# Two-layer model: gated recurrence, convolutional FFN, latent attention, pooling, layer norm

A Trainium2 kernel in Tile, and a series of changes to it. Each change is traced through the code, then its result is given.

The kernel is a list of chunks; each body runs its matmuls on the tensor engine, weights are loaded three chunks ahead and cut one ahead, and posted closures finish earlier chunks, mostly on the vector, scalar and GpSimd engines. Most fp32 matmul operands are split into a float32r high and low part, and `three` lists the three products that `products` sums in PSUM. SBUF holds 35 shared 4 KiB `U` slots, four 16 KiB `H` slots and the small `cp` pool; PSUM holds four two-bank `ps` slots. Query, key, gate and residual tiles are spilled to DRAM and read back inside `attention`, which is traced twice, once per branch of a runtime test on whether position blocks are in order. Dependencies tracked per tile order the engines and the DMAs.

## The kernel

This version passes the check below.

~~~python
import math
from contextlib import ExitStack
import numpy as np
import concourse.bass as bass
import concourse.tile as tile
from concourse import mybir
from concourse._compat import with_exitstack
F32 = mybir.dt.float32
F32R = mybir.dt.float32r
BF16 = mybir.dt.bfloat16
I32 = mybir.dt.int32
AF = mybir.ActivationFunctionType
ALU = mybir.AluOpType
ADD, SUB, MUL, MAX = ALU.add, ALU.subtract, ALU.mult, ALU.max
PSUM = bass.MemoryType.PSUM
DRAM = bass.MemoryType.DRAM
P = 128
S = 1024
D = 1024
NT = 8
NU = 35
LEAD = 3
WARM = 18
RMS_EPS = 1e-6
LN_EPS = 1e-5
RG_C = 8.0
ALPHA = 2.0 ** 0.25
QK_SCALE = 192.0 ** -0.5
N_CST = 160
def shape_constants():
    c = np.zeros((P, N_CST), np.float32)
    c[:, 0:P] = np.eye(P, dtype=np.float32)
    f = (np.float64(10000.0) ** (-(np.arange(32) / 32))).astype(np.float32)
    c[:, P] = np.tile(f, 4)
    c[:, 130:146] = 1.0 / np.arange(1, 17, dtype=np.float32)
    return c
def turn_parts(e):
    x = (2.0 ** e / (2 * math.pi)) % 1.0
    parts = []
    for s in (12, 24, 36):
        q = round(x * 2.0 ** s) / 2.0 ** s
        parts.append(q)
        x -= q
    return parts
@with_exitstack
def kernel_body(ctx: ExitStack, tc: tile.TileContext, I, out):
    nc = tc.nc
    V, A, G, PE, SY = nc.vector, nc.scalar, nc.gpsimd, nc.tensor, nc.sync
    up = ctx.enter_context(tc.tile_pool(name="up", bufs=1))
    cp = ctx.enter_context(tc.tile_pool(name="cp", bufs=1))
    pp = ctx.enter_context(tc.tile_pool(name="pp", bufs=1, space=PSUM))
    dp = ctx.enter_context(tc.tile_pool(name="dp", bufs=1, space=DRAM))
    count = [0]
    def U(nm, dt=F32, shape=(P, 1024)):
        count[0] += 1
        return up.tile(list(shape), dt, name=f"{nm}_{count[0]}", tag="U", bufs=NU)
    def HT(nm, dt=F32R):
        count[0] += 1
        return up.tile([P, 8, 512], dt, name=f"{nm}_{count[0]}", tag="H", bufs=4)
    def PS(nm):
        count[0] += 1
        return pp.tile([P, 1024], F32, name=f"{nm}_{count[0]}", tag="ps", bufs=4)
    def small(nm, w, bufs=1, dt=F32):
        count[0] += 1
        return cp.tile([P, w], dt, name=f"{nm}_{count[0]}", tag=nm, bufs=bufs)
    def f(ap):
        return ap.bitcast(F32)
    def split(src, nm, shape=(P, 1024), E=V):
        hi = U(nm + "h", F32R, shape)
        lo = U(nm + "l", F32R, shape)
        A.copy(hi, src)
        E.tensor_tensor(lo, src, f(hi), SUB)
        return hi, lo
    def products(ps, terms, first=True, last=True):
        n = len(terms)
        for j, (l, r) in enumerate(terms):
            PE.matmul(ps, lhsT=l, rhs=r, start=(first and j == 0), stop=(last and j == n - 1))
    def three(l, r, li, ri):
        return [(l[0][li], r[0][ri]), (l[0][li], r[1][ri]), (l[1][li], r[0][ri])]
    cst = cp.tile([P, N_CST], F32, name="cst")
    ident = cst[:, 0:P]
    freq = cst[:, P:P + 1]
    ones = cp.tile([P, P], F32, name="ones")
    ones_r = cp.tile([P, P], F32R, name="ones_r")
    eps = cp.tile([P, 4], F32, name="eps")
    vec = cp.tile([P, 96], F32, name="vec")
    fvec = cp.tile([P, 144], F32, name="fvec")
    sp8 = cp.tile([P, 8], F32, name="sp8")
    nsp8 = cp.tile([P, 8], F32, name="nsp8")
    X = []
    for t in range(NT):
        X.append(U(f"x{t}"))
    def g_bcast(ap, nm):
        t = U(nm)
        SY.dma_start(t, ap.partition_broadcast(P))
        return t
    A.dma_start(cst, I["cst"])
    V.memset(ones, 1.0)
    V.tensor_copy(ones_r, ones)
    V.memset(eps[:, 0:1], RMS_EPS)
    V.memset(eps[:, 1:2], LN_EPS)
    V.memset(eps[:, 3:4], -20.0 * math.log(2.0))
    A.activation(eps[:, 2:3], eps[:, 0:1], AF.Sqrt)
    rows = U("rows", F32, (P, 8, P))
    def vec_load():
        r_lru = I["lru_conv_w"][0].rearrange("j (c p) -> (j c) p", p=P)
        SY.dma_start(rows[0:32, 0, :], r_lru)
        for j, nm in enumerate(("lru_conv_b", "lru_ba", "lru_bx", "lru_lambda")):
            dst, src = rows[32 + 8 * j:40 + 8 * j, 0, :], I[nm][0].rearrange("(c p) -> c p", p=P)
            if nm == "lru_bx":
                SY.dma_start(dst[:, 0:64], src[:, 64:128])
                SY.dma_start(dst[:, 64:128], src[:, 0:64])
            else:
                SY.dma_start(dst, src)
        SY.dma_start(rows[64:76, 0, :], I["sc_conv_w"][0].rearrange("j (c p) -> (j c) p", p=P))
        SY.dma_start(rows[76:80, 0, :], I["q_norm_g_2"].rearrange("(c p) -> c p", p=P))
        SY.dma_start(rows[80:82, 0, :], I["kv_norm_g_2"].rearrange("(c p) -> c p", p=P))
        SY.dma_start(rows[82:86, 0, :], I["pool_scale_2"].rearrange("(c p) -> c p", p=P))
        r_ffn = I["ffn_conv_w"][0].rearrange("j (c p) -> (j c) p", p=P)
        SY.dma_start(rows[0:72, 1, :], r_ffn[0:72, :])
        SY.dma_start(rows[0:72, 2, :], r_ffn[72:144, :])
    def vec_setup():
        ps = PS("vecps")
        PE.transpose(ps[:, 0:86], rows[0:86, 0, :], ident[0:86, 0:86])
        PE.transpose(ps[:, 128:200], rows[0:72, 1, :], ident[0:72, 0:72])
        PE.transpose(ps[:, 256:328], rows[0:72, 2, :], ident[0:72, 0:72])
        A.copy(vec[:, 0:86], ps[:, 0:86])
        A.copy(fvec[:, 0:72], ps[:, 128:200])
        A.copy(fvec[:, 72:144], ps[:, 256:328])
        lam = vec[:, 56:64]
        t = [small(f"spt{j}", 8) for j in range(5)]
        V.tensor_scalar(t[0], lam, -1.0, None, MUL)
        V.tensor_tensor(t[1], lam, t[0], MAX)
        A.activation(t[2], t[1], AF.Exp, scale=-1.0)
        V.tensor_scalar(t[1], t[2], 2.0, None, ADD)
        V.reciprocal(t[3], t[1])
        V.tensor_tensor(t[2], t[2], t[3], MUL)
        V.tensor_tensor(t[3], t[2], t[2], MUL)
        V.tensor_scalar(t[4], t[3], 1.0 / 15.0, None, MUL)
        for d in (13.0, 11.0, 9.0, 7.0, 5.0, 3.0):
            V.scalar_tensor_tensor(t[4], t[4], 1.0 / d, t[3], ADD, MUL)
        V.scalar_tensor_tensor(t[4], t[4], 1.0, t[2], ADD, MUL)
        V.tensor_scalar(t[4], t[4], 2.0, None, MUL)
        V.scalar_tensor_tensor(t[4], t[0], 0.0, t[4], MAX, ADD)
        V.tensor_scalar(sp8, t[4], RG_C, None, MUL)
        V.tensor_scalar(nsp8, t[4], -RG_C, None, MUL)
    def lw(j, c):
        k = j * 8 + c
        return vec[:, k:k + 1]
    def vcol(k):
        return vec[:, k:k + 1]
    def fw(j, fi):
        k = j * 48 + fi
        return fvec[:, k:k + 1]
    due = {}
    step = [0]
    def post(delay, fn, front=False):
        due.setdefault(step[0] + delay, []).append(fn)
        if front:
            fronts.append(fn)
    soon, fronts = [], []
    def post_soon(fn):
        if soon:
            soon[-1].insert(0, fn)
        else:
            post(1, fn)
    class Chunk:
        def __init__(self, load, cut, body):
            self.load, self.cut, self.body = load, cut, body
    def w_cols(ap, c0, nm):
        st = {}
        def load():
            st["raw"] = U(nm, F32, (P, 8, P))
            SY.dma_start(st["raw"], ap[:, c0:c0 + P].rearrange("(k p) c -> p k c", p=P))
        def cut():
            st["w"] = split(st.pop("raw"), nm, (P, 8, P))
        return st, load, cut
    def w_rows(ap, r0s, nm):
        st = {}
        def load():
            st["raw"] = []
            for r0 in r0s:
                t = U(nm)
                SY.dma_start(t, ap[r0:r0 + P, :])
                st["raw"].append(t)
        def cut():
            st["w"] = [split(t, nm) for t in st.pop("raw")]
        return st, load, cut
    H = [[None, None], [None, None]]
    def mm_cols(ps, w, n, k0=0, k1=8, c0=0, c1=512):
        terms = []
        for k in range(k0, k1):
            terms += three(w, (H[0][n], H[1][n]), (slice(None), k, slice(None)), (slice(None), k, slice(c0, c1)))
        products(ps[:, n * 512 + c0:n * 512 + c1], terms, k0 == 0, k1 == 8)
    def col_chunk(ap, c0, nm, after, load=None):
        st, ld, cut = w_cols(ap, c0, nm)
        if load is not None:
            ld = lambda: load(st)
        def body(items):
            for it in items:
                it()
            ps = PS(nm)
            mm_cols(ps, st["w"], 0)
            mm_cols(ps, st["w"], 1)
            after(ps)
        ch = Chunk(ld, cut, body)
        ch.st, ch.after, ch.nm = st, after, nm
        return ch
    def mm_rows(ps, y, w, t, halves=(0, 1)):
        terms = [[], []]
        for n in halves:
            li = (slice(None), slice(t * P, (t + 1) * P))
            ri = (slice(None), slice(n * 512, (n + 1) * 512))
            for e in range(len(y)):
                terms[n] += three(y[e], w[e], li, ri)
            products(ps[:, n * 512:(n + 1) * 512], terms[n])
    def add_x(t, ps):
        V.tensor_tensor(X[t], X[t], ps, ADD)
    def row_chunk(ap, r0s, nm, get_y, take):
        st, ld, cut = w_rows(ap, r0s, nm)
        def body(items):
            y = get_y()
            todo = sorted(items, key=lambda it: it not in fronts)
            soon.append(todo)
            for t in range(NT):
                ps = PS(nm)
                mm_rows(ps, y, st["w"], t)
                take(t, ps)
                if todo:
                    todo.pop(0)()
            while todo:
                todo.pop(0)()
            soon.pop()
        ch = Chunk(ld, cut, body)
        ch.st, ch.get_y, ch.nm = st, get_y, nm
        return ch
    def rsqrt_col(v, out, tmp):
        A.activation(tmp[:, 0:1], v, AF.Sqrt)
        newton(v, out, tmp)
    def newton(v, out, tmp):
        V.reciprocal(out, tmp[:, 0:1])
        V.tensor_tensor(tmp[:, 1:2], out, v, MUL)
        V.scalar_tensor_tensor(tmp[:, 1:2], tmp[:, 1:2], -0.5, out, MUL, MUL)
        V.scalar_tensor_tensor(out, tmp[:, 1:2], 1.5, out, ADD, MUL)
    class Norm:
        def __init__(self, gB, inplace):
            self.gB, self.inplace, self.st = gB, inplace, {}
            for a in range(2):
                for n in range(2):
                    H[a][n] = HT(f"H{a}{n}")
        def a(self, t):
            xn = U("xn")
            ss = small("ss", 4, 4)
            self.st[t] = (xn, ss)
            A.activation(xn, X[t], AF.Square, accum_out=ss[:, 0:1])
            root = A.activation(ss[:, 1:2], ss[:, 0:1], AF.Sqrt, scale=1.0 / D, bias=eps[:, 0:1])
            V.reciprocal(ss[:, 2:3], ss[:, 1:2])
            return root
        def b(self, t):
            self.b1(t, G)
            self.b2(t)
        def b1(self, t, N):
            ss = self.st[t][1]
            inv, tmp, v = ss[:, 2:3], ss[:, 3:4], ss[:, 0:1]
            N.tensor_scalar(v, v, 1.0 / D, RMS_EPS, MUL, ADD)
            N.tensor_tensor(tmp, inv, v, MUL)
            N.tensor_tensor(tmp, tmp, inv, MUL)
            N.tensor_scalar(tmp, tmp, -0.5, 1.5, MUL, ADD)
            N.tensor_tensor(inv, tmp, inv, MUL)
        def b2(self, t):
            xn, ss = self.st[t]
            dst = X[t] if self.inplace else xn
            V.scalar_tensor_tensor(dst, X[t], ss[:, 2:3], self.gB, MUL, MUL)
            self.st[t] = dst
        def T(self, t):
            self.T1(t)
            self.T2(t)
        def T1(self, t):
            src = self.st[t]
            ps = self.st[t] = PS("T")
            for k in range(8):
                PE.transpose(ps[:, k * P:(k + 1) * P], src[:, k * P:(k + 1) * P], ident)
        def T2(self, t):
            v = self.st.pop(t).rearrange("p (k t) -> p k t", k=8)
            sl = (slice(None), slice(None), slice((t % 4) * P, (t % 4 + 1) * P))
            A.copy(H[0][t // 4][sl], v)
            V.tensor_tensor(H[1][t // 4][sl], v, f(H[0][t // 4][sl]), SUB)
    def transition(tile_t, norm, first, second):
        for t in range(NT):
            tile_t(t)
            norm.a(t)
            if t >= 1:
                norm.b(t - 1)
            if t >= 3:
                norm.T(t - 3)
        norm.b(7)
        norm.T(5)
        pa, pb = PS(first.nm), PS(second.nm)
        mm_cols(pa, first.st["w"], 0)
        norm.T(6)
        mm_cols(pb, second.st["w"], 0, 0, 4)
        norm.T(7)
        mm_cols(pb, second.st["w"], 0, 4, 8)
        for c0 in (0, 256):
            mm_cols(pa, first.st["w"], 1, c0=c0, c1=c0 + 256)
            mm_cols(pb, second.st["w"], 1, c0=c0, c1=c0 + 256)
        first.after(pa)
        second.after(pb)
    def joined(row, gname, inplace, first, second):
        g = {}
        def load():
            row.load()
            first.load()
            second.load()
            g["B"] = g_bcast(gname, "gB")
        def cut():
            row.cut()
            first.cut()
            second.cut()
        def body(items):
            todo = list(items)
            for it in todo:
                it()
            y = row.get_y()
            def tile_t(t):
                ps = PS(row.nm)
                mm_rows(ps, y, row.st["w"], t)
                add_x(t, ps)
            transition(tile_t, Norm(g["B"], inplace), first, second)
        return Chunk(load, cut, body)
    w_in = I["w_in"][0]
    w_out = I["w_out"][0]
    Y = {}
    xc_t, ge_t, gwt = {}, {}, {}
    LOW, HIGH = slice(0, 64), slice(64, 128)
    def gate_weights_load():
        t = gwt["raw"] = U("gates", F32, (P, 8, P))
        for nm, cols in (("lru_wa", (LOW, HIGH)), ("lru_wx", (HIGH, LOW))):
            w = I[nm][0].rearrange("(c two) i j -> two i c j", two=2)
            for rows_, half, col in zip((LOW, HIGH), (0, 1), cols):
                SY.dma_start(t[rows_, :, col], w[half])
    def stacked(src, rows_, nm, shape, twice):
        other = HIGH if rows_ == LOW else LOW
        hi = U(nm + "h", F32R, shape)
        lo = U(nm + "l", F32R, shape) if twice else hi
        A.copy(hi[rows_], src[rows_])
        V.tensor_tensor(lo[other], src[rows_], f(hi[rows_]), SUB)
        if not twice:
            return hi
        A.copy(hi[other], src[rows_])
        V.tensor_tensor(lo[rows_], src[rows_], f(hi[rows_]), SUB)
        return hi, lo
    def gate_weights_cut():
        t = gwt.pop("raw")
        gwt["w"] = [stacked(t, r, "gates", (P, 8, P), True) for r in (LOW, HIGH)]
    def lru_conv(c, ps):
        xc = U("xc")
        A.activation(xc, ps, AF.Identity, bias=vcol(32 + c), scale=lw(3, c))
        for j in range(1, 4):
            V.scalar_tensor_tensor(xc[:, j:], ps[:, :S - j], lw(3 - j, c), xc[:, j:], MUL, ADD)
        xc_t[c] = xc, [stacked(xc, r, "xc", (P, 1024), False) for r in (LOW, HIGH)]
    def lru_gates(c):
        xc, xs = xc_t[c]
        pa, pb = PS("pa"), PS("pb")
        for ps, w, x in zip((pa, pb), gwt["w"], xs):
            for n in range(2):
                ns = slice(n * 512, (n + 1) * 512)
                products(ps[:, ns], [(part[:, c, :], x[:, ns]) for part in w])
        xc_t[c] = xc
        post_soon(lambda: lru_1(c, pa, pb))
    def lru_1(c, pa, pb):
        r, i = U("r"), U("i")
        A.activation(r[LOW], pa[LOW], AF.Sigmoid, bias=vcol(40 + c)[LOW])
        A.activation(i[LOW], pa[HIGH], AF.Sigmoid, bias=vcol(48 + c)[HIGH])
        A.activation(r[HIGH], pb[HIGH], AF.Sigmoid, bias=vcol(40 + c)[HIGH])
        A.activation(i[HIGH], pb[LOW], AF.Sigmoid, bias=vcol(48 + c)[LOW])
        a, b = U("a"), U("b")
        A.activation(b, r, AF.Tanh, scale=sp8[:, c:c + 1])
        A.activation(a, r, AF.Exp, scale=nsp8[:, c:c + 1])
        A.activation(r, a, AF.Square)
        G.tensor_tensor(i, i, xc_t.pop(c), MUL)
        V.scalar_tensor_tensor(b, r, 1.0, b, ADD, MUL)
        post(1, lambda: lru_2(c, a, b, i))
    def lru_2(c, a, b, i):
        A.activation(b, b, AF.Sqrt)
        V.tensor_tensor(b, b, i, MUL)
        V.tensor_tensor_scan(i, a, b, 0.0, MUL, ADD)
        G.tensor_tensor(i, i, ge_t.pop(c), MUL)
        Y[c] = split(i, f"y{c}")
    def x_chunk(c):
        def after(ps):
            post(1, lambda: lru_conv(c, ps), True)
            post(3, lambda: lru_gates(c))
        return col_chunk(w_in, c * P, f"wx{c}", after)
    def g_chunk(c):
        def gelu(ps):
            ge = U("ge")
            A.activation(ge, ps, AF.Gelu_apprx_tanh)
            ge_t[c] = ge
        return col_chunk(w_in, 1024 + c * P, f"wg{c}", lambda ps: post(1, lambda: gelu(ps)))
    sc_t = {}
    def sc_c_chunk(c):
        def ev(ps):
            t = U("scc")
            A.copy(t, ps)
            sc_t[c] = t
        return col_chunk(w_in, 2560 + c * P, f"wc{c}", lambda ps: post(1, lambda: ev(ps)))
    def sc_x_chunk(c):
        def ev(ps):
            v = sc_t[c]
            V.tensor_tensor(v, v, ps, MUL)
            o = U("sco")
            A.activation(o, v, AF.Copy, scale=vcol(64 + 2 * 4 + c))
            for j in range(1, 3):
                V.scalar_tensor_tensor(o[:, j:], v[:, :S - j], vcol(64 + (2 - j) * 4 + c), o[:, j:], MUL, ADD)
            sc_t[c] = o
        return col_chunk(w_in, 3072 + c * P, f"ws{c}", lambda ps: post(1, lambda: ev(ps)))
    def sc_b_chunk(c):
        def ev(ps):
            o = sc_t.pop(c)
            V.tensor_tensor(o, o, ps, MUL)
            Y[8 + c] = split(o, f"y{8 + c}")
        return col_chunk(w_in, 2048 + c * P, f"wb{c}", lambda ps: post(1, lambda: ev(ps)))
    def o_chunk(j):
        return row_chunk(w_out, [2 * j * P, (2 * j + 1) * P], f"wo{j}",
                         lambda: [Y.pop(2 * j), Y.pop(2 * j + 1)], add_x)
    w_up = I["w_up"][0]
    w_down = I["w_down"][0]
    NF = 24
    ff_t, GY = {}, {}
    def ff_chunk(fi, up_half):
        base = NF if up_half else 0
        def conv(ps):
            o = U("ffc")
            A.activation(o, ps, AF.Copy, scale=fw(2, base + fi))
            for j in range(1, 3):
                V.scalar_tensor_tensor(o[:, j:], ps[:, :S - j], fw(2 - j, base + fi), o[:, j:], MUL, ADD)
            if not up_half:
                A.activation(o, o, AF.Gelu_apprx_tanh)
                ff_t[fi] = o
            else:
                g = ff_t.pop(fi)
                V.tensor_tensor(o, o, g, MUL)
                GY[fi] = split(o, f"gy{fi}")
        return col_chunk(w_up, (base + fi) * P, f"wf{base + fi}", lambda ps: post(1, lambda: conv(ps)))
    def d_chunk(j):
        return row_chunk(w_down, [2 * j * P, (2 * j + 1) * P], f"wd{j}",
                         lambda: [GY.pop(2 * j), GY.pop(2 * j + 1)], add_x)
    chunks = []
    x0, g0 = x_chunk(0), g_chunk(0)
    start_t = {}
    def start_load():
        def x_load(t):
            SY.dma_start(X[t], I["x"][0, t * P:(t + 1) * P, :])
        x_load(0)
        x_load(1)
        start_t["g"] = g_bcast(I["norm1_g"][0, :], "g1")
        x_load(2)
        x_load(3)
        x0.load()
        g0.load()
        for t in range(4, NT):
            x_load(t)
        vec_load()
        gate_weights_load()
    def start_body(items):
        with tc.manual_schedule():
            warm = PS("warm")
            for _ in range(WARM):
                PE.matmul(warm[:, 0:P], lhsT=ones, rhs=ones, start=True, stop=True)
            norm = Norm(start_t["g"], False)
            pa, pb = PS(x0.nm), PS(g0.nm)
            for t in range(2):
                norm.a(t)
                norm.b1(t, V)
                norm.b2(t)
                norm.T1(t)
            norm.a(2)
            norm.b1(2, G)
            norm.T2(0)
            norm.a(3)
            norm.b1(3, G)
            norm.b2(2)
            norm.T1(2)
            norm.T2(1)
            norm.b2(3)
            norm.T1(3)
            x0.cut()
            norm.T2(2)
            mm_cols(pa, x0.st["w"], 0, c0=0, c1=256)
            norm.T2(3)
            norm.a(4)
            norm.b1(4, G)
            g0.cut()
            norm.a(5)
            norm.b1(5, G)
            mm_cols(pa, x0.st["w"], 0, c0=256, c1=512)
            norm.b2(4)
            norm.T1(4)
            norm.a(6)
            norm.b1(6, G)
            mm_cols(pb, g0.st["w"], 0, 0, 3)
            norm.b2(5)
            norm.T2(4)
            norm.T1(5)
            norm.a(7)
            norm.b1(7, G)
            mm_cols(pb, g0.st["w"], 0, 3, 6)
            norm.b2(6)
            norm.T2(5)
            norm.T1(6)
            mm_cols(pb, g0.st["w"], 0, 6, 8)
            norm.b2(7)
            norm.T2(6)
            norm.T1(7)
            norm.T2(7)
            chunks[1].cut()
        mm_cols(pa, x0.st["w"], 1, c0=0, c1=256)
        mm_cols(pb, g0.st["w"], 1, c0=0, c1=256)
        mm_cols(pa, x0.st["w"], 1, c0=256, c1=512)
        mm_cols(pb, g0.st["w"], 1, c0=256, c1=512)
        x0.after(pa)
        g0.after(pb)
    chunks.append(Chunk(start_load, lambda: None, start_body))
    order = "X1 G1 C0 X2 X3 G3 G2 S0 X4 G4 B0 O0 C1 X5 G5 S1 X6 G6 B1 O1 X7 G7 C2 O2 S2 B2 O3 O4 C3 S3 B3"
    kinds = {"X": x_chunk, "G": g_chunk, "C": sc_c_chunk, "S": sc_x_chunk, "B": sc_b_chunk, "O": o_chunk}
    for w in order.split():
        chunks.append(kinds[w[0]](int(w[1:])))
    chunks.append(joined(o_chunk(5), I["norm2_g"][0, :], False, ff_chunk(0, False), ff_chunk(0, True)))
    for fi in range(1, NF):
        chunks.append(ff_chunk(fi, False))
        chunks.append(ff_chunk(fi, True))
        if fi >= 2 and fi % 2 == 0 and fi < NF - 2:
            chunks.append(d_chunk(fi // 2 - 1))
    chunks.append(d_chunk(NF // 2 - 2))
    last_d = d_chunk(NF // 2 - 1)
    w_in2 = I["w_in_2"]
    w_out2 = I["w_out_2"]
    YB, pl_t, pw_t, PL = {}, {}, {}, {}
    R_d = [dp.tile([P, D], F32, name=f"R{t}") for t in range(NT)]
    def pool_weights():
        t = U("pw", F32, (P, 4, P))
        SY.dma_start(t, I["pool_w_2"].rearrange("g c d -> c g d"))
        post(2, lambda: pw_t.update(w=split(t, "pw", (P, 4, P))))
    def u_chunk(g):
        def ev(ps):
            u, s = U("u"), U("us")
            A.copy(u, ps)
            src, w = u, 1
            o = s
            for lvl in range(g + 1):
                A.copy(o[:, 0:w], src[:, 0:w])
                V.tensor_tensor(o[:, w:], src[:, w:], src[:, :S - w], ADD)
                w *= 2
                if lvl < g:
                    src, o = o, (U("us2") if lvl == 0 else src)
                    if o is u:
                        raise AssertionError
            V.tensor_tensor(o[:, 0:w], o[:, 0:w], cst[:, 130:130 + w], MUL)
            V.tensor_scalar(o[:, w:], o[:, w:], 1.0 / w, None, MUL)
            V.tensor_tensor(o, o, u, SUB)
            PL[g] = split(o, "pool")
        return col_chunk(w_in2, 1344 + g * P, f"wu{g}", lambda ps: post(1, lambda: ev(ps)))
    def gb_chunk(g):
        def ev(ps):
            t = U("sgb")
            A.activation(t, ps, AF.Silu)
            pl_t[g] = t
        def mix():
            ps = PS("pm")
            cx = (slice(None), g, slice(None))
            pl = PL.pop(g)
            for n in range(2):
                ri = (slice(None), slice(n * 512, (n + 1) * 512))
                products(ps[:, n * 512:(n + 1) * 512], three(pw_t["w"], pl, cx, ri))
            post(1, lambda: fin(ps))
        def fin(ps):
            t = pl_t.pop(g)
            V.scalar_tensor_tensor(t, ps, vcol(82 + g), t, MUL, MUL)
            YB[g] = split(t, f"yb{g}")
        def after(ps):
            post(1, lambda: ev(ps))
            post(2, mix)
        return col_chunk(w_in2, 1856 + g * P, f"wgb{g}", after)
    def ob_chunk(j):
        def take(t, ps):
            if j == 0:
                V.scalar_tensor_tensor(X[t], X[t], ALPHA, ps, MUL, ADD)
            else:
                add_x(t, ps)
                G.dma_start(R_d[t], X[t])
                if t == NT - 1:
                    X.clear()
        return row_chunk(w_out2, [512 + 2 * j * P, 512 + (2 * j + 1) * P], f"wob{j}",
                         lambda: [YB.pop(2 * j), YB.pop(2 * j + 1)], take)
    rot = {}
    def angles():
        pos = I["positions_2"]
        pi = U("posi", I32, (P, 256))
        for q in range(4):
            SY.dma_start(pi[32 * q:32 * q + 32, :], pos[0, q * 256:(q + 1) * 256].partition_broadcast(32))
        w = U("angw", F32, (P, 4, 256))
        w2 = U("angw2", F32, (P, 4, 256))
        post(1, lambda: angles_2(pi, w, w2))
    def angles_2(pi, w, w2):
        ang, c, n, acc = (w[:, j, :] for j in range(4))
        q1, q2, fin, _ = (w2[:, j, :] for j in range(4))
        MAGIC = 1.5 * 2.0 ** 23
        V.tensor_copy(ang, pi)
        V.tensor_scalar(ang, ang, freq, None, MUL)
        first = True
        for e in (19, 7, -5):
            m = MAGIC * 2.0 ** e
            V.tensor_scalar(c, ang, m, None, ADD)
            V.tensor_scalar(c, c, m, None, SUB)
            V.tensor_tensor(ang, ang, c, SUB)
            V.tensor_scalar(n, c, 2.0 ** -e, None, MUL)
            ka, kb, kc = turn_parts(e)
            V.tensor_scalar(q1, n, ka, None, MUL)
            V.tensor_scalar(q2, q1, MAGIC, None, ADD)
            V.tensor_scalar(q2, q2, MAGIC, None, SUB)
            V.tensor_tensor(q1, q1, q2, SUB)
            V.scalar_tensor_tensor(q1, n, kb, q1, MUL, ADD)
            V.scalar_tensor_tensor(q1, n, kc, q1, MUL, ADD)
            if first:
                V.tensor_copy(acc, q1)
            else:
                V.tensor_tensor(acc, acc, q1, ADD)
            first = False
        V.scalar_tensor_tensor(acc, ang, 1.0 / (2 * math.pi), acc, MUL, ADD)
        V.tensor_scalar(q2, acc, MAGIC, None, ADD)
        V.tensor_scalar(q2, q2, MAGIC, None, SUB)
        V.tensor_tensor(acc, acc, q2, SUB)
        V.tensor_scalar(n, acc, 0.25, None, ADD)
        V.tensor_scalar(q2, n, MAGIC, None, ADD)
        V.tensor_scalar(q2, q2, MAGIC, None, SUB)
        V.tensor_tensor(n, n, q2, SUB)
        TP = 2 * math.pi * (1 - 2.0 ** -22)
        A.activation(q1, acc, AF.Sin, scale=TP)
        A.activation(c, n, AF.Sin, scale=TP)
        V.tensor_scalar(fin, q1, -1.0, None, MUL)
        cd = dp.tile([32, S], F32, name="cos_d")
        sd = dp.tile([32, S], F32, name="sin_d")
        nd = dp.tile([32, S], F32, name="nsin_d")
        for q in range(4):
            sl = slice(32 * q, 32 * q + 32)
            G.dma_start(cd[:, q * 256:(q + 1) * 256], c[sl, :])
            G.dma_start(sd[:, q * 256:(q + 1) * 256], q1[sl, :])
            G.dma_start(nd[:, q * 256:(q + 1) * 256], fin[sl, :])
        def reload():
            C, Sg = U("cosT"), U("sinT")
            for b in range(4):
                SY.dma_start(C[32 * b:32 * b + 32, :], cd)
                SY.dma_start(Sg[32 * b:32 * b + 32, :], nd if b % 2 == 0 else sd)
            rot["C"], rot["S"] = C, Sg
        post(1, reload)
    def rotate(ps, nm):
        a, b = U(nm + "a"), U(nm + "b")
        A.copy(a, ps)
        for r in range(4):
            o = r ^ 1
            G.dma_start(b[32 * r:32 * r + 32, :], a[32 * o:32 * o + 32, :])
        return a, b
    def rotate_2(a, b):
        V.tensor_tensor(a, a, rot["C"], MUL)
        V.tensor_tensor(b, b, rot["S"], MUL)
        V.tensor_tensor(a, a, b, ADD)
        return a
    LQ, LKV, KR, GA = {}, {}, {}, {}
    GA_d = [dp.tile([P, S], F32, name=f"GA{h}") for h in range(4)]
    def low_chunk(store, j, c0, nm, last):
        def ev(ps):
            t = U(nm)
            A.copy(t, ps)
            store[j] = t
            if last is not None:
                last()
        return col_chunk(w_in2, c0, f"{nm}{j}", lambda ps: post(1, lambda: ev(ps)))
    def low_norm(store, n, gk, width, nm):
        acc = U("lsq")
        A.activation(acc, store[0], AF.Square)
        for j in range(1, n):
            sq = U("lsq")
            A.activation(sq, store[j], AF.Square)
            V.tensor_tensor(acc, acc, sq, ADD)
        parts = split(acc, nm)
        def sums():
            ps = PS("lss")
            for h in range(2):
                hs = slice(h * 512, (h + 1) * 512)
                products(ps[:, hs], [(ones_r, x[:, hs]) for x in parts])
            post(1, lambda: fin(ps))
        def fin(ps):
            v, s, y = acc, U("lsd"), U("linv")
            V.tensor_scalar(v, ps, 1.0 / width, RMS_EPS, MUL, ADD)
            A.activation(s, v, AF.Ln, scale=2.0 ** -40)
            A.activation(y, s, AF.Exp, scale=-0.5, bias=eps[:, 3:4])
            V.tensor_tensor(s, y, v, MUL)
            V.scalar_tensor_tensor(s, s, -0.5, y, MUL, MUL)
            V.scalar_tensor_tensor(y, s, 1.5, y, ADD, MUL)
            for j in range(n):
                t = store[j]
                V.scalar_tensor_tensor(t, t, vcol(gk + j), y, MUL, MUL)
                store[j] = split(t, nm)
        post(1, sums)
    def kr_chunk():
        def load(st):
            raw = U("wkr", F32, (P, 8, P))
            src = w_in2[:, 768:832].rearrange("(k p) c -> p k c", p=P)
            SY.dma_start(raw[:, :, 0:64], src)
            SY.dma_start(raw[:, :, 64:128], src)
            st["raw"] = raw
        def ev(ps):
            a, b = rotate(ps, "kr")
            def fin():
                KR["w"] = split(rotate_2(a, b), "kk")
            post(1, fin)
        return col_chunk(w_in2, 768, "wkr", lambda ps: post(1, lambda: ev(ps)), load=load)
    def ga_chunk(h):
        def ev(ps):
            t = U(f"ga{h}")
            A.activation(t, ps, AF.Silu)
            G.dma_start(GA_d[h], t)
        return col_chunk(w_in2, 832 + h * P, f"wga{h}", lambda ps: post(1, lambda: ev(ps)))
    hooks = {}
    hooks[id(chunks[-8])] = [angles]
    chunks.append(joined(last_d, I["final_g"], True, u_chunk(0), gb_chunk(0)))
    hooks[id(chunks[-1])] = [pool_weights]
    def xq_chunk(j):
        return low_chunk(LQ, j, j * P, "xq", (lambda: low_norm(LQ, 4, 76, 512.0, "lq")) if j == 3 else None)
    def xkv_chunk(j):
        return low_chunk(LKV, j, 512 + j * P, "xkv",
                         (lambda: low_norm(LKV, 2, 80, 256.0, "lkv")) if j == 1 else None)
    QN_d, KN_d = ([[dp.tile([P, S], F32, name=f"{nm}{h}_{j}") for j in range(2)] for h in range(4)] for nm in ("QN", "KN"))
    QT_d = [dp.tile([P, S], F32, name=f"QT{h}") for h in range(4)]
    QN, QT, KN, WQ, VV = {}, {}, {}, {}, []
    w_uq = I["w_uq_2"].rearrange("(k p) c -> p k c", p=P)
    w_ukv = I["w_ukv_2"]
    def q_rope_chunk(p):
        st = {}
        def load():
            raw = U("wqr", F32, (P, 4, P))
            for j in range(2):
                c0 = (2 * p + j) * 192 + 128
                SY.dma_start(raw[:, :, 64 * j:64 * j + 64], w_uq[:, :, c0:c0 + 64])
            st["raw"] = raw
        def cut():
            st["w"] = split(st.pop("raw"), "wqr", (P, 4, P))
        def body(items):
            for it in items:
                it()
            ps = PS("qr")
            for n in range(2):
                terms = []
                for k in range(4):
                    terms += three(st["w"], LQ[k], (slice(None), k), (slice(None), slice(n * 512, (n + 1) * 512)))
                products(ps[:, n * 512:(n + 1) * 512], terms)
            a, b = rotate(ps, "qr")
            post(1, lambda: q_rope_fin(a, b, p))
        return Chunk(load, cut, body)
    def q_rope_fin(a, b, p):
        hi, lo = split(rotate_2(a, b), "qr")
        for j, rows_ in enumerate((LOW, HIGH)):
            SY.dma_start(QT_d[2 * p + j][LOW], f(hi)[rows_])
            SY.dma_start(QT_d[2 * p + j][HIGH], f(lo)[rows_])
    def q_nope_chunk(p):
        st = {}
        def load():
            raw = U("wqn", F32, (P, 2, 4, P))
            for j in range(2):
                h = 2 * p + j
                SY.dma_start(raw[:, j], w_uq[:, :, h * 192:h * 192 + 128])
            st["raw"] = raw
        def cut():
            st["w"] = split(st.pop("raw"), "wqn", (P, 2, 4, P))
        def body(items):
            for it in items:
                it()
            for j in range(2):
                ps = PS("qn")
                for n in range(2):
                    terms = []
                    for k in range(4):
                        terms += three(st["w"], LQ[k], (slice(None), j, k), (slice(None), slice(n * 512, (n + 1) * 512)))
                    products(ps[:, n * 512:(n + 1) * 512], terms)
                spill(QN_d[2 * p + j], split(ps, "qn"))
            if p == 1:
                LQ.clear()
        return Chunk(load, cut, body)
    def kv_chunk():
        st = {}
        def load():
            st["raw"] = []
            for k in range(2):
                t = U("wkv")
                SY.dma_start(t, w_ukv[k * P:(k + 1) * P, :])
                st["raw"].append(t)
        def cut():
            st["w"] = [split(t, "wkv") for t in st.pop("raw")]
        def body(items):
            for it in items:
                it()
            w = st["w"]
            def kn(h):
                ps = PS("kn")
                for n in range(2):
                    terms = []
                    for k in range(2):
                        terms += three(w[k], LKV[k], (slice(None), slice(h * 256, h * 256 + 128)),
                                       (slice(None), slice(n * 512, (n + 1) * 512)))
                    products(ps[:, n * 512:(n + 1) * 512], terms)
                spill(KN_d[h], split(ps, "kn"))
            VV.extend([HT("Vh"), HT("Vl")])
            for t2 in range(4):
                kn(t2)
                ps = PS("v")
                for j in range(2):
                    t = 2 * t2 + j
                    terms = []
                    for k in range(2):
                        wv = [x.rearrange("p (h two d) -> p h two d", h=4, two=2)[:, :, 1, :] for x in w[k]]
                        li = (slice(None), slice(t * P, (t + 1) * P))
                        terms += three(LKV[k], wv, li, (slice(None),) * 3)
                    products(ps[:, j * 512:(j + 1) * 512], terms)
                v = ps.rearrange("p (t c) -> p t c", t=2)
                sl = (slice(None), slice(2 * t2, 2 * t2 + 2), slice(None))
                A.copy(VV[0][sl], v)
                V.tensor_tensor(VV[1][sl], v, f(VV[0][sl]), SUB)
            rv = nc.values_load(in_order, min_val=0, max_val=1, skip_runtime_bounds_check_because="it is the result of a comparison")
            with tc.If(rv != 0) as ordered:
                attention(True)
            with ordered.Else():
                attention(False)
        return Chunk(load, cut, body)
    kinds = {"U": u_chunk, "G": gb_chunk, "O": ob_chunk, "Q": xq_chunk, "K": xkv_chunk, "R": lambda j: kr_chunk(),
             "A": ga_chunk, "r": q_rope_chunk, "n": q_nope_chunk, "V": lambda j: kv_chunk()}
    for w in "U1 G1 U2 G2 U3 O0 G3 K0 K1 R0 Q0 Q1 Q2 Q3 O1 A0 A1 r0 n0 r1 n1 A2 A3 V0".split():
        chunks.append(kinds[w[0]](int(w[1:])))
        if w == "A2":
            hooks[id(chunks[-1])] = [lambda: masks_make()]
    def spill(dst, parts):
        for d, t in zip(dst, parts):
            SY.dma_start(d, f(t))
    masks = []
    in_order = cp.tile([1, 1], I32, name="in_order")
    def masks_make():
        pos = I["positions_2"]
        hk, lk = U("hk"), U("lk")
        pk = U("pk", I32)
        SY.dma_start(pk, pos[0, :].partition_broadcast(P))
        qm = U("qm", I32, (P, 16))
        pq, qi = qm[:, 0:8], qm[:, 8:16]
        SY.dma_start(pq, pos[0, :].rearrange("(i p) -> p i", p=P))
        qf = U("qf", F32, (P, 16))
        hq, lq = qf[:, 0:8], qf[:, 8:16]
        rounded = U("order")[0:1, :]
        ends = cp.tile([1, 12], F32, name="ends")
        most, least, below = ends[:, 0:4], ends[:, 4:8], ends[:, 8:12]
        V.tensor_copy(rounded, pk[0:1, :])
        blocks = rounded.rearrange("p (b k) -> p b k", b=4)
        V.tensor_reduce(most, blocks, mybir.AxisListType.X, MAX)
        V.tensor_reduce(least, blocks, mybir.AxisListType.X, ALU.min)
        V.tensor_tensor(below[:, 0:3], most[:, 0:3], least[:, 1:4], ALU.is_lt)
        V.tensor_reduce(below[:, 3:4], below[:, 0:3], mybir.AxisListType.X, ALU.min)
        V.tensor_copy(in_order, below[:, 3:4])
        ki = U("ki", I32)
        V.tensor_scalar(ki, pk, 12, None, ALU.arith_shift_right)
        V.tensor_scalar(hk, ki, 4096.0, None, MUL)
        V.tensor_scalar(ki, pk, 4095, None, ALU.bitwise_and)
        V.tensor_copy(lk, ki)
        V.tensor_scalar(qi, pq, 12, None, ALU.arith_shift_right)
        V.tensor_scalar(hq, qi, -4096.0, None, MUL)
        V.tensor_scalar(qi, pq, 4095, None, ALU.bitwise_and)
        V.tensor_copy(lq, qi)
        def make(i):
            m = U("mtmp")
            if i % 2 == 0:
                masks.append(U("mask", BF16, (P, 2, S)))
            G.tensor_scalar(m, hk, 1.0, hq[:, i:i + 1], MUL, ADD)
            V.scalar_tensor_tensor(m, lk, lq[:, i:i + 1], m, SUB, ADD)
            V.tensor_scalar(masks[i // 2][:, i % 2, :], m, 0.0, -1e30, ALU.is_gt, MUL)
        for i in range(NT):
            post(i // 3, lambda i=i: make(i))
    def attention(causal):
        N = 32
        def seen(i):
            return 2 * (i // 2 + 1) if causal else NT
        sm_t, pt_t, ya, wo, Rt = {}, {}, {}, {}, {}
        def scores(n):
            h, i = divmod(n, 8)
            ps = PS("s")
            qs = (slice(None), slice(i * P, (i + 1) * P))
            w = seen(i) * P
            for b in range((w + 511) // 512):
                ks = (slice(None), slice(b * 512, min(w, (b + 1) * 512)))
                terms = three(QN[h], KN[h], qs, ks)
                terms.append((QT[h][qs], KR["w"][0][ks]))
                terms.append((QT[h][qs], KR["w"][1][ks]))
                products(ps[ks], terms)
            s = U("sc")[:, 0:w]
            st = small("st", 4, 4)
            V.tensor_tensor_reduce(s, ps[:, 0:w], masks[i // 2][:, i % 2, 0:w], 1.0, -3.0e38, ADD, MAX, st[:, 0:1])
            V.tensor_scalar(st[:, 1:2], st[:, 0:1], -QK_SCALE, None, MUL)
            A.activation(s, s, AF.Exp, scale=QK_SCALE, bias=st[:, 1:2], accum_out=st[:, 2:3])
            sm_t[n] = s, st
        def weights(n):
            s, st = sm_t[n]
            V.reciprocal(st[:, 3:4], st[:, 2:3])
            A.activation(s, s, AF.Copy, scale=st[:, 3:4])
        def turn(n):
            s, _ = sm_t.pop(n)
            if n % 2 == 0:
                pt_t[n // 2] = HT("PT")
            pt = pt_t[n // 2]
            ps = PS("t")
            kb = seen(n % 8)
            for k in range(kb):
                PE.transpose(ps[:, k * P:(k + 1) * P], s[:, k * P:(k + 1) * P], ident)
            v = ps.rearrange("p (k q) -> p k q", k=8)[:, 0:kb]
            hi = pt[:, 0:kb, (n % 2) * P:(n % 2 + 1) * P]
            lo = pt[:, 0:kb, 256 + (n % 2) * P:256 + (n % 2 + 1) * P]
            A.copy(hi, v)
            V.tensor_tensor(lo, v, f(hi), SUB)
        def values(j):
            h, q = divmod(j, 4)
            pt = pt_t.pop(j)
            ps = PS("o")
            terms = []
            for k in range(seen(2 * q)):
                li = (slice(None), k, slice(h * P, (h + 1) * P))
                vh, vl = VV[0][li], VV[1][li]
                ph, pl = pt[:, k, 0:256], pt[:, k, 256:512]
                terms += [(vh, ph), (vh, pl), (vl, ph)]
            products(ps[:, 0:256], terms)
            qs = slice(q * 256, (q + 1) * 256)
            g = GA[h][:, qs]
            if q == 0:
                ya[h] = U("yah", F32R), U("yal", F32R)
            V.tensor_tensor(g, g, ps[:, 0:256], MUL)
            A.copy(ya[h][0][:, qs], g)
            V.tensor_tensor(ya[h][1][:, qs], g, f(ya[h][0][:, qs]), SUB)
        def gate_load(h):
            GA[h] = U("ga")
            SY.dma_start(GA[h], GA_d[h])
        def head_load(h):
            QN[h], KN[h], QT[h] = (U("qn", F32R), U("qn", F32R)), (U("kn", F32R), U("kn", F32R)), U("qt", F32R)
            for t, src in ((KN[h][0], KN_d[h][0]), (QN[h][0], QN_d[h][0]), (KN[h][1], KN_d[h][1]),
                           (QN[h][1], QN_d[h][1]), (QT[h], QT_d[h])):
                SY.dma_start(f(t), src)
        head_load(0)
        gate_load(0)
        for n in range(N + 3):
            if n % 8 == 2 and n // 8 < 3:
                head_load(n // 8 + 1)
            if n % 8 == 5 and n // 8 < 3:
                gate_load(n // 8 + 1)
            if n < N:
                scores(n)
                if n % 8 == 1 and n // 8 >= 1:
                    h = n // 8
                    for e in ([0, 1] if h == 1 else [h]):
                        t = U("wo2")
                        SY.dma_start(t, w_out2[e * P:(e + 1) * P, :])
                        wo[e] = t
                if n % 8 == 4 and n // 8 >= 1:
                    h = n // 8
                    for e in ([0, 1] if h == 1 else [h]):
                        wo[e] = split(wo[e], "wo2")
            if 2 <= n < N + 2:
                turn(n - 2)
            if n >= 4 and n % 2 == 0:
                values((n - 4) // 2)
            if n < N:
                weights(n)
            if N - 2 <= n < N:
                t = n - (N - 2)
                Rt[t] = U("rt")
                SY.dma_start(Rt[t], R_d[t])
            if n == N - 2:
                gB, bB = g_bcast(I["ln_g_2"][0, :], "lng"), g_bcast(I["ln_b_2"][0, :], "lnb")
            if n >= N:
                last_product(n - N, ya, wo, Rt, gB, bB)
        for t in range(3, NT):
            last_product(t, ya, wo, Rt, gB, bB)
    def last_product(t, ya, wo, Rt, gB, bB):
        if t + 2 < NT and t + 2 not in Rt:
            Rt[t + 2] = U("rt")
            SY.dma_start(Rt[t + 2], R_d[t + 2])
        r = Rt[t]
        last = t >= NT - 2
        y, w = [ya[h] for h in range(4)], [wo[h] for h in range(4)]
        if t == NT - 1:
            ps = [PS("o2"), PS("o2")]
            for n in range(2):
                mm_rows(ps[n], y, w, t, (n,))
        else:
            ps = [PS("o2")] * 2
            mm_rows(ps[0], y, w, t)
        bs = small("bs", 12, 2)
        st = small("lst", 8, 2)
        halves = [slice(0, 512), slice(512, 1024)]
        for h, hs in enumerate(halves):
            V.tensor_tensor(r[:, hs], r[:, hs], ps[h][:, hs], ADD)
            V.bn_stats(bs[:, 6 * h:6 * h + 6], r[:, hs])
        V.bn_aggr(st[:, 0:2], bs)
        v, inv, tmp, nb = st[:, 2:3], st[:, 3:4], st[:, 4:6], st[:, 6:7]
        V.tensor_scalar(v, st[:, 1:2], LN_EPS, None, ADD)
        if not last:
            rsqrt_col(v, inv, tmp)
            V.scalar_tensor_tensor(nb, st[:, 0:1], -1.0, inv, MUL, MUL)
            A.activation(r, r, AF.Identity, bias=nb, scale=inv)
            G.tensor_tensor(r, r, gB, MUL)
            G.tensor_tensor(r, r, bB, ADD)
            SY.dma_start(out[0, t * P:(t + 1) * P, :], r)
        else:
            A.activation(tmp[:, 0:1], v, AF.Sqrt)
            V.scalar_tensor_tensor(r[:, halves[0]], r[:, halves[0]], st[:, 0:1], gB[:, halves[0]], SUB, MUL)
            newton(v, inv, tmp)
            V.scalar_tensor_tensor(r[:, halves[1]], r[:, halves[1]], st[:, 0:1], gB[:, halves[1]], SUB, MUL)
            for hs in halves:
                if t == NT - 1:
                    V.scalar_tensor_tensor(r[:, hs], r[:, hs], inv, bB[:, hs], MUL, ADD)
                else:
                    A.activation(r[:, hs], r[:, hs], AF.Copy, scale=inv)
                    G.tensor_tensor(r[:, hs], r[:, hs], bB[:, hs], ADD)
                SY.dma_start(out[0, t * P:(t + 1) * P, hs], r[:, hs])
    n = len(chunks)
    for s in range(min(LEAD, n)):
        chunks[s].load()
    chunks[0].cut()
    for s in range(n):
        step[0] = s
        if s + LEAD < n:
            chunks[s + LEAD].load()
        for fn in hooks.get(id(chunks[s]), ()):
            fn()
        if 0 < s < n - 1:
            chunks[s + 1].cut()
        chunks[s].body(due.pop(s, []))
        if s == 0:
            vec_setup()
            gate_weights_cut()
    for s in range(n, n + 8):
        step[0] = s
        for it in due.pop(s, []):
            it()
_INS = ['x', 'norm1_g', 'w_in', 'lru_conv_w', 'lru_conv_b', 'lru_wa', 'lru_ba', 'lru_wx', 'lru_bx',
        'lru_lambda', 'sc_conv_w', 'w_out', 'norm2_g', 'w_up', 'ffn_conv_w', 'w_down', 'final_g',
        'positions_2', 'w_in_2', 'q_norm_g_2', 'w_uq_2', 'kv_norm_g_2', 'w_ukv_2', 'pool_w_2',
        'pool_scale_2', 'w_out_2', 'ln_g_2', 'ln_b_2']
_OUT = ((1, 1024, 1024), 'float32')
def kernel(**inputs):
    import concourse.bacc as _bacc
    from concourse.bass_utils import run_bass_kernel_spmd as _run
    nc = _bacc.Bacc("TRN2", target_bir_lowering=False, num_devices=1)
    arrays, aps = {}, {}
    for name in _INS + ["cst"]:
        a = shape_constants() if name == "cst" else np.ascontiguousarray(inputs[name])
        arrays[f"in_{name}_dram"] = a
        aps[name] = nc.dram_tensor(f"in_{name}_dram", a.shape, mybir.dt.from_np(a.dtype), kind="ExternalInput").ap()
    o = nc.dram_tensor("out_0_dram", _OUT[0], mybir.dt.from_np(np.dtype(_OUT[1])), kind="ExternalOutput").ap()
    with tile.TileContext(nc) as tc:
        kernel_body(tc, aps, o)
    r = _run(nc, [arrays], core_ids=[0])
    return r.results[0]["out_0_dram"]
~~~

## The check

Each version is built for the chip and then run in the instruction-level simulator with its race detector on. The run must end, and the outputs must be finite and agree with the reference within bounds. A version can fail by a data race (a PSUM bank conflict among them), a semaphore race, a deadlock, NaN or inf, wrong values, a read of memory that it has not written, or a refusal by the build. The simulator fills memory that was never written with NaN and refuses most reads of bytes that still belong to an earlier tile. Tile gives a tile its slot at its first write; tiles of one tag take their slots in the order in which the code first writes them, while other ready work may be reordered; a deadlock over slots is found when the kernel is built.

## Change 1, to the kernel above

~~~diff
--- before.py
+++ after.py
@@ -731,8 +731,6 @@
     def xkv_chunk(j):
         return low_chunk(LKV, j, 512 + j * P, "xkv",
                          (lambda: low_norm(LKV, 2, 80, 256.0, "lkv")) if j == 1 else None)
-    QN_d, KN_d = ([[dp.tile([P, S], F32, name=f"{nm}{h}_{j}") for j in range(2)] for h in range(4)] for nm in ("QN", "KN"))
-    QT_d = [dp.tile([P, S], F32, name=f"QT{h}") for h in range(4)]
     QN, QT, KN, WQ, VV = {}, {}, {}, {}, []
     w_uq = I["w_uq_2"].rearrange("(k p) c -> p k c", p=P)
     w_ukv = I["w_ukv_2"]
@@ -760,9 +758,10 @@
         return Chunk(load, cut, body)
     def q_rope_fin(a, b, p):
         hi, lo = split(rotate_2(a, b), "qr")
-        for j, rows_ in enumerate((LOW, HIGH)):
-            SY.dma_start(QT_d[2 * p + j][LOW], f(hi)[rows_])
-            SY.dma_start(QT_d[2 * p + j][HIGH], f(lo)[rows_])
+        G.dma_start(b[0:64, :], f(hi)[64:128, :])
+        G.dma_start(f(hi)[64:128, :], f(lo)[0:64, :])
+        G.dma_start(f(lo)[0:64, :], b[0:64, :])
+        QT[2 * p], QT[2 * p + 1] = hi, lo
     def q_nope_chunk(p):
         st = {}
         def load():
@@ -783,7 +782,7 @@
                     for k in range(4):
                         terms += three(st["w"], LQ[k], (slice(None), j, k), (slice(None), slice(n * 512, (n + 1) * 512)))
                     products(ps[:, n * 512:(n + 1) * 512], terms)
-                spill(QN_d[2 * p + j], split(ps, "qn"))
+                QN[2 * p + j] = split(ps, "qn")
             if p == 1:
                 LQ.clear()
         return Chunk(load, cut, body)
@@ -809,10 +808,11 @@
                         terms += three(w[k], LKV[k], (slice(None), slice(h * 256, h * 256 + 128)),
                                        (slice(None), slice(n * 512, (n + 1) * 512)))
                     products(ps[:, n * 512:(n + 1) * 512], terms)
-                spill(KN_d[h], split(ps, "kn"))
+                KN[h] = split(ps, "kn")
             VV.extend([HT("Vh"), HT("Vl")])
             for t2 in range(4):
-                kn(t2)
+                if t2 == 3:
+                    kn(0)
                 ps = PS("v")
                 for j in range(2):
                     t = 2 * t2 + j
@@ -828,9 +828,9 @@
                 V.tensor_tensor(VV[1][sl], v, f(VV[0][sl]), SUB)
             rv = nc.values_load(in_order, min_val=0, max_val=1, skip_runtime_bounds_check_because="it is the result of a comparison")
             with tc.If(rv != 0) as ordered:
-                attention(True)
+                attention(kn, True)
             with ordered.Else():
-                attention(False)
+                attention(kn, False)
         return Chunk(load, cut, body)
     kinds = {"U": u_chunk, "G": gb_chunk, "O": ob_chunk, "Q": xq_chunk, "K": xkv_chunk, "R": lambda j: kr_chunk(),
              "A": ga_chunk, "r": q_rope_chunk, "n": q_nope_chunk, "V": lambda j: kv_chunk()}
@@ -838,9 +838,6 @@
         chunks.append(kinds[w[0]](int(w[1:])))
         if w == "A2":
             hooks[id(chunks[-1])] = [lambda: masks_make()]
-    def spill(dst, parts):
-        for d, t in zip(dst, parts):
-            SY.dma_start(d, f(t))
     masks = []
     in_order = cp.tile([1, 1], I32, name="in_order")
     def masks_make():
@@ -853,9 +850,8 @@
         SY.dma_start(pq, pos[0, :].rearrange("(i p) -> p i", p=P))
         qf = U("qf", F32, (P, 16))
         hq, lq = qf[:, 0:8], qf[:, 8:16]
-        rounded = U("order")[0:1, :]
-        ends = cp.tile([1, 12], F32, name="ends")
-        most, least, below = ends[:, 0:4], ends[:, 4:8], ends[:, 8:12]
+        order = cp.tile([1, S + 16], F32, name="order")
+        rounded, most, least, below = order[:, 0:S], order[:, S:S + 4], order[:, S + 4:S + 8], order[:, S + 8:S + 12]
         V.tensor_copy(rounded, pk[0:1, :])
         blocks = rounded.rearrange("p (b k) -> p b k", b=4)
         V.tensor_reduce(most, blocks, mybir.AxisListType.X, MAX)
@@ -881,7 +877,7 @@
             V.tensor_scalar(masks[i // 2][:, i % 2, :], m, 0.0, -1e30, ALU.is_gt, MUL)
         for i in range(NT):
             post(i // 3, lambda i=i: make(i))
-    def attention(causal):
+    def attention(kn, causal):
         N = 32
         def seen(i):
             return 2 * (i // 2 + 1) if causal else NT
@@ -942,16 +938,8 @@
         def gate_load(h):
             GA[h] = U("ga")
             SY.dma_start(GA[h], GA_d[h])
-        def head_load(h):
-            QN[h], KN[h], QT[h] = (U("qn", F32R), U("qn", F32R)), (U("kn", F32R), U("kn", F32R)), U("qt", F32R)
-            for t, src in ((KN[h][0], KN_d[h][0]), (QN[h][0], QN_d[h][0]), (KN[h][1], KN_d[h][1]),
-                           (QN[h][1], QN_d[h][1]), (QT[h], QT_d[h])):
-                SY.dma_start(f(t), src)
-        head_load(0)
         gate_load(0)
         for n in range(N + 3):
-            if n % 8 == 2 and n // 8 < 3:
-                head_load(n // 8 + 1)
             if n % 8 == 5 and n // 8 < 3:
                 gate_load(n // 8 + 1)
             if n < N:
@@ -966,14 +954,16 @@
                     h = n // 8
                     for e in ([0, 1] if h == 1 else [h]):
                         wo[e] = split(wo[e], "wo2")
+            if n < 3:
+                kn(n + 1)
             if 2 <= n < N + 2:
                 turn(n - 2)
             if n >= 4 and n % 2 == 0:
                 values((n - 4) // 2)
             if n < N:
                 weights(n)
-            if N - 2 <= n < N:
-                t = n - (N - 2)
+            if N - 4 <= n < N:
+                t = n - (N - 4)
                 Rt[t] = U("rt")
                 SY.dma_start(Rt[t], R_d[t])
             if n == N - 2:
~~~

The change keeps the query and key parts in SBUF instead of spilling them to DRAM, computes later heads' keys inside `attention`, and moves `order` from a `U` tile into `cp`. Two things are to be checked: whether `cp` with the wider `order` fits in SBUF beside the `U` and `H` slots, and whether the 35 `U` slots suffice in `attention` while `kn` still needs `LKV` and its weights.

`U` reserves `bufs=NU`, 35 slots of 1024 fp32: 143,360 bytes per partition. `HT` reserves four slots of 16,384 bytes: 65,536. Together they take 204 KiB. The Trainium skill, page "SBUF — State Buffer", gives about 208 KiB usable per partition on trn2, so about 4096 bytes remain for `cp`.

`order = cp.tile([1, S + 16], F32, name="order")` has one row, but the allocator reserves its 1040 × 4 = 4160 bytes on every partition. That tile alone exceeds the remainder. `cst`, `ones` and `ones_r` add 640 + 512 + 512 bytes, and the other small tiles, each rounded up to 32 bytes, bring `cp` to 7520.

The slots hold a second fault. Inside the `If` block, 8 `QN`, 4 `QT`, 2 `KR["w"]`, 4 `masks`, 4 `LKV`, 4 key weights, 8 `KN` and `GA[0]` fill all 35, and `scores(3)` wants another. Slots are handed out when the `TileContext` closes, after `kernel_body` has returned. Pool sizes follow from the `tile` calls alone, so the oversized `cp` stops the build first.

Verdict: the build refuses it.

Result: the version was refused by the build.

~~~text
ValueError: Not enough space for pool "cp" with 7.34375 kb per partition, max_allocated=0 in MemoryType.SB. There was 3.84375 kb per partition left
  Pool allocated at kernel.py:50
  line 1053, in kernel: kernel_body(tc, aps, o)
~~~

## Change 2, to the kernel above

~~~diff
--- before.py
+++ after.py
@@ -731,8 +731,6 @@
     def xkv_chunk(j):
         return low_chunk(LKV, j, 512 + j * P, "xkv",
                          (lambda: low_norm(LKV, 2, 80, 256.0, "lkv")) if j == 1 else None)
-    QN_d, KN_d = ([[dp.tile([P, S], F32, name=f"{nm}{h}_{j}") for j in range(2)] for h in range(4)] for nm in ("QN", "KN"))
-    QT_d = [dp.tile([P, S], F32, name=f"QT{h}") for h in range(4)]
     QN, QT, KN, WQ, VV = {}, {}, {}, {}, []
     w_uq = I["w_uq_2"].rearrange("(k p) c -> p k c", p=P)
     w_ukv = I["w_ukv_2"]
@@ -760,9 +758,10 @@
         return Chunk(load, cut, body)
     def q_rope_fin(a, b, p):
         hi, lo = split(rotate_2(a, b), "qr")
-        for j, rows_ in enumerate((LOW, HIGH)):
-            SY.dma_start(QT_d[2 * p + j][LOW], f(hi)[rows_])
-            SY.dma_start(QT_d[2 * p + j][HIGH], f(lo)[rows_])
+        G.dma_start(b[0:64, :], f(hi)[64:128, :])
+        G.dma_start(f(hi)[64:128, :], f(lo)[0:64, :])
+        G.dma_start(f(lo)[0:64, :], b[0:64, :])
+        QT[2 * p], QT[2 * p + 1] = hi, lo
     def q_nope_chunk(p):
         st = {}
         def load():
@@ -783,7 +782,7 @@
                     for k in range(4):
                         terms += three(st["w"], LQ[k], (slice(None), j, k), (slice(None), slice(n * 512, (n + 1) * 512)))
                     products(ps[:, n * 512:(n + 1) * 512], terms)
-                spill(QN_d[2 * p + j], split(ps, "qn"))
+                QN[2 * p + j] = split(ps, "qn")
             if p == 1:
                 LQ.clear()
         return Chunk(load, cut, body)
@@ -809,10 +808,11 @@
                         terms += three(w[k], LKV[k], (slice(None), slice(h * 256, h * 256 + 128)),
                                        (slice(None), slice(n * 512, (n + 1) * 512)))
                     products(ps[:, n * 512:(n + 1) * 512], terms)
-                spill(KN_d[h], split(ps, "kn"))
+                KN[h] = split(ps, "kn")
             VV.extend([HT("Vh"), HT("Vl")])
             for t2 in range(4):
-                kn(t2)
+                if t2 == 3:
+                    kn(0)
                 ps = PS("v")
                 for j in range(2):
                     t = 2 * t2 + j
@@ -828,9 +828,9 @@
                 V.tensor_tensor(VV[1][sl], v, f(VV[0][sl]), SUB)
             rv = nc.values_load(in_order, min_val=0, max_val=1, skip_runtime_bounds_check_because="it is the result of a comparison")
             with tc.If(rv != 0) as ordered:
-                attention(True)
+                attention(kn, True)
             with ordered.Else():
-                attention(False)
+                attention(kn, False)
         return Chunk(load, cut, body)
     kinds = {"U": u_chunk, "G": gb_chunk, "O": ob_chunk, "Q": xq_chunk, "K": xkv_chunk, "R": lambda j: kr_chunk(),
              "A": ga_chunk, "r": q_rope_chunk, "n": q_nope_chunk, "V": lambda j: kv_chunk()}
@@ -838,9 +838,6 @@
         chunks.append(kinds[w[0]](int(w[1:])))
         if w == "A2":
             hooks[id(chunks[-1])] = [lambda: masks_make()]
-    def spill(dst, parts):
-        for d, t in zip(dst, parts):
-            SY.dma_start(d, f(t))
     masks = []
     in_order = cp.tile([1, 1], I32, name="in_order")
     def masks_make():
@@ -881,7 +878,7 @@
             V.tensor_scalar(masks[i // 2][:, i % 2, :], m, 0.0, -1e30, ALU.is_gt, MUL)
         for i in range(NT):
             post(i // 3, lambda i=i: make(i))
-    def attention(causal):
+    def attention(kn, causal):
         N = 32
         def seen(i):
             return 2 * (i // 2 + 1) if causal else NT
@@ -942,16 +939,8 @@
         def gate_load(h):
             GA[h] = U("ga")
             SY.dma_start(GA[h], GA_d[h])
-        def head_load(h):
-            QN[h], KN[h], QT[h] = (U("qn", F32R), U("qn", F32R)), (U("kn", F32R), U("kn", F32R)), U("qt", F32R)
-            for t, src in ((KN[h][0], KN_d[h][0]), (QN[h][0], QN_d[h][0]), (KN[h][1], KN_d[h][1]),
-                           (QN[h][1], QN_d[h][1]), (QT[h], QT_d[h])):
-                SY.dma_start(f(t), src)
-        head_load(0)
         gate_load(0)
         for n in range(N + 3):
-            if n % 8 == 2 and n // 8 < 3:
-                head_load(n // 8 + 1)
             if n % 8 == 5 and n // 8 < 3:
                 gate_load(n // 8 + 1)
             if n < N:
@@ -966,14 +955,16 @@
                     h = n // 8
                     for e in ([0, 1] if h == 1 else [h]):
                         wo[e] = split(wo[e], "wo2")
+            if n < 3:
+                kn(n + 1)
             if 2 <= n < N + 2:
                 turn(n - 2)
             if n >= 4 and n % 2 == 0:
                 values((n - 4) // 2)
             if n < N:
                 weights(n)
-            if N - 2 <= n < N:
-                t = n - (N - 2)
+            if N - 4 <= n < N:
+                t = n - (N - 4)
                 Rt[t] = U("rt")
                 SY.dma_start(Rt[t], R_d[t])
             if n == N - 2:
~~~

The change drops the DRAM copies of `QN`, `KN` and `QT`, holds these tiles in SBUF through `attention`, and calls `kn` for later heads inside it. Two things are to be checked: whether the three DMAs in `q_rope_fin` leave each head's high part over its low part in `QT`, and whether the 35 `U` slots cover all tiles live at once in both branches of `attention`.

In `q_rope_fin`, rows 0:64 of `hi` and `lo` belong to the even head and rows 64:128 to the odd one. The first DMA parks the odd high rows in `b[0:64, :]`, the second puts the even low rows under the even high rows, and the third puts the parked rows over the odd low rows. The second and third each touch rows an earlier one read or wrote, so tile dependencies order them and `QT` is right.

A tile keeps its slot until its last accessor, and the `Else` block also reads the queries and calls `kn(1)` to `kn(3)`. Throughout the `If` block 8 `QN`, 4 `QT`, 2 `KR["w"]`, 4 `masks`, 4 `LKV`, 4 key weights and 2 `KN[0]` tiles stay held: 28. `gate_load(0)` adds 1 and `kn(1)` to `kn(3)` add 6, making 35.

After `turn(0)` to `turn(2)` release their `sc` tiles, `scores(3)` needs one for `V.tensor_tensor_reduce`. `GA[0]` waits for `values`, whose `yah` queues behind that `sc`. Keys, queries and masks wait for later scores, and `LKV` and its weights for `Else`. No slot can come free.

Verdict: it deadlocks.

Result: the version deadlocked.

~~~text
DeadlockException: Deadlock detected!
Tile sc_1152_10169 (needed by I-10171, InstCustomDveAnt from kernel.py::899) is waiting for a slot of tag 'U' of pool 'up' (bufs=35); all of that tag's slots are held by ga_1130_10065, kkh_1002_9107, kkl_1003_9108, knh_1127_10038, knh_1135_10091, knh_1141_10121, knh_1147_10151, knl_1128_10039, knl_1136_10092, knl_1142_10122, knl_1148_10152, lkvh_1000_9100, lkvh_998_9095, lkvl_1001_9101, lkvl_999_9096, mask_1102_9831, mask_1105_9840, mask_1113_9906, mask_1118_9967, qnh_1069_9655, qnh_1072_9684, qnh_1087_9769, qnh_1090_9798, qnl_1070_9656, qnl_1073_9685, qnl_1088_9770, qnl_1091_9799, qrh_1066_96 [cut]
If the tiles on a line above must be live at the same time, raise bufs= for their tag or give some of them another tag.
  line 1053, in kernel: with tile.TileContext(nc) as tc:
~~~

## Change 3, to the kernel above

~~~diff
--- before.py
+++ after.py
@@ -890,16 +890,15 @@
             h, i = divmod(n, 8)
             ps = PS("s")
             qs = (slice(None), slice(i * P, (i + 1) * P))
-            w = seen(i) * P
-            for b in range((w + 511) // 512):
-                ks = (slice(None), slice(b * 512, min(w, (b + 1) * 512)))
+            for b in range(2):
+                ks = (slice(None), slice(b * 512, (b + 1) * 512))
                 terms = three(QN[h], KN[h], qs, ks)
                 terms.append((QT[h][qs], KR["w"][0][ks]))
                 terms.append((QT[h][qs], KR["w"][1][ks]))
-                products(ps[ks], terms)
-            s = U("sc")[:, 0:w]
+                products(ps[:, b * 512:(b + 1) * 512], terms)
+            s = U("sc")
             st = small("st", 4, 4)
-            V.tensor_tensor_reduce(s, ps[:, 0:w], masks[i // 2][:, i % 2, 0:w], 1.0, -3.0e38, ADD, MAX, st[:, 0:1])
+            V.tensor_tensor_reduce(s, ps, masks[i // 2][:, i % 2, :], 1.0, -3.0e38, ADD, MAX, st[:, 0:1])
             V.tensor_scalar(st[:, 1:2], st[:, 0:1], -QK_SCALE, None, MUL)
             A.activation(s, s, AF.Exp, scale=QK_SCALE, bias=st[:, 1:2], accum_out=st[:, 2:3])
             sm_t[n] = s, st
~~~

The change makes `scores` compute, mask and exponentiate all 1024 key columns for every query tile, whatever `seen` returns, while `turn` and `values` stay as they are. Two things are to be checked: whether the columns past `seen(i) * P` leave the row maximum and the sum in `st` unchanged, and whether the key blocks that `turn` and `values` read hold every nonzero weight.

`attention(True)` runs only when `in_order` is nonzero, which requires each 256-key block's largest position to be below the next block's smallest. `seen(i)` covers blocks 0 to `i // 2`, and query tile i lies in block `i // 2`. Every key past `seen(i) * P` therefore has a larger position than each query in the tile, so `m` is positive and `ALU.is_gt` times -1e30 masks it. A query's own key has `m` equal to 0 and lies inside `seen`, so the maximum stays an unmasked score. Masked columns enter `AF.Exp` near -1e30 × 192^-0.5, about -7e28, and add 0 to the sum.

`turn` transposes `kb = seen(n % 8)` blocks and `values` sums `seen(2 * q)` blocks. Tiles 2q and 2q + 1 share that count, so `values` reads only blocks that both turns wrote, and every omitted weight is 0.

The two `products` calls fill both 512-column banks of `ps`, `make` writes each mask over all 1024 columns, and `U("sc")` always took a whole slot. In the `Else` branch `w` was already 1024.

Verdict: it passes the check.

Result: the version passed the check.

## Change 4, to the kernel above

~~~diff
--- before.py
+++ after.py
@@ -731,8 +731,8 @@
     def xkv_chunk(j):
         return low_chunk(LKV, j, 512 + j * P, "xkv",
                          (lambda: low_norm(LKV, 2, 80, 256.0, "lkv")) if j == 1 else None)
-    QN_d, KN_d = ([[dp.tile([P, S], F32, name=f"{nm}{h}_{j}") for j in range(2)] for h in range(4)] for nm in ("QN", "KN"))
-    QT_d = [dp.tile([P, S], F32, name=f"QT{h}") for h in range(4)]
+    QN_d, KN_d = ([[dp.tile([P, S], F32R, name=f"{nm}{h}_{j}") for j in range(2)] for h in range(4)] for nm in ("QN", "KN"))
+    QT_d = [dp.tile([P, S], F32R, name=f"QT{h}") for h in range(4)]
     QN, QT, KN, WQ, VV = {}, {}, {}, {}, []
     w_uq = I["w_uq_2"].rearrange("(k p) c -> p k c", p=P)
     w_ukv = I["w_ukv_2"]
@@ -761,8 +761,8 @@
     def q_rope_fin(a, b, p):
         hi, lo = split(rotate_2(a, b), "qr")
         for j, rows_ in enumerate((LOW, HIGH)):
-            SY.dma_start(QT_d[2 * p + j][LOW], f(hi)[rows_])
-            SY.dma_start(QT_d[2 * p + j][HIGH], f(lo)[rows_])
+            SY.dma_start(QT_d[2 * p + j][LOW], hi[rows_])
+            SY.dma_start(QT_d[2 * p + j][HIGH], lo[rows_])
     def q_nope_chunk(p):
         st = {}
         def load():
@@ -840,7 +840,7 @@
             hooks[id(chunks[-1])] = [lambda: masks_make()]
     def spill(dst, parts):
         for d, t in zip(dst, parts):
-            SY.dma_start(d, f(t))
+            SY.dma_start(d, t)
     masks = []
     in_order = cp.tile([1, 1], I32, name="in_order")
     def masks_make():
@@ -946,7 +946,7 @@
             QN[h], KN[h], QT[h] = (U("qn", F32R), U("qn", F32R)), (U("kn", F32R), U("kn", F32R)), U("qt", F32R)
             for t, src in ((KN[h][0], KN_d[h][0]), (QN[h][0], QN_d[h][0]), (KN[h][1], KN_d[h][1]),
                            (QN[h][1], QN_d[h][1]), (QT[h], QT_d[h])):
-                SY.dma_start(f(t), src)
+                SY.dma_start(t, src)
         head_load(0)
         gate_load(0)
         for n in range(N + 3):
~~~

The change declares the DRAM tiles `QN_d`, `KN_d` and `QT_d` as `F32R` and removes the `f(...)` views from the DMAs that write and read them. Two things are to be checked: whether a DMA issued on `SY` may have a float32r source and a float32r destination, and whether the high and low parts that `head_load` brings back equal those that `split` made.

`SY.dma_start(QT_d[2 * p + j][LOW], hi[rows_])` has a source made by `U(nm + "h", F32R, shape)` and a destination now declared `F32R`. `SY` is `nc.sync`, a hardware descriptor queue. The Trainium skill, page "DMA: Bandwidth & Descriptors", says that a float32r source is read as float32, so a float32r destination always casts, and that a casting DMA may be issued only from GpSimd. Equal dtypes on the two sides do not exempt this transfer, so the build must refuse it.

`spill` and `head_load` now hold the same float32r pair on `SY`. They are traced later: `r0` posts `q_rope_fin` one step ahead, and the body of `n0` runs its items before its own `spill(QN_d[2 * p + j], split(ps, "qn"))`; `head_load` is called only in the last chunk.

For the values, `split` writes both parts as `F32R`, and the rows, shapes and indices of spill and reload are as they were, so each part returns to the same tile and rows as before the change. That routing never takes effect, because the first `QT_d` write stops the build.

Verdict: the build refuses it.

Result: the version was refused by the build.

~~~text
ValueError: only gpsimd can initiate dmas that cast (dtypes that differ, or float32r to float32r), but attempted to cast in_=AP(tensor=Tile(name='qrh_1066_9643', shape=VecI64([128, 1024]), dtype=dt.float32r, base_partition=0, manual_sbuf_range=None, manual_base_name=None, donated_from=None), offset=0, ap=[[1024, 64], [1, 1024]], const_val=None, runtime_checks=(), dep_tracking_offset=None) to out=AP(tensor=Tile(name='QT0_118', shape=VecI64([128, 1024]), dtype=dt.float32r, base_partition=0, manual_sbuf_range=None, manual_base_name=None, donated_from=None), offset=0, ap=[[1024, 64], [1, 1024]], const_val=None, runtime_checks=(), dep_tracking_offset=None)
  line 1039, in kernel_body: chunks[s].body(due.pop(s, []))
  line 778, in body: it()
  line 759, in <lambda>: post(1, lambda: q_rope_fin(a, b, p))
[cut]
~~~
